# Second-half down projection (`down12`): two of the Winograd weight sums built by accumulating DMAs on the GpSimd queue, the remaining sums moved to VectorE, and the temporaries re-cut into four single slots

A Trainium2 kernel in Tile, reviewed for correctness before it was run.

## The reference

~~~python
import jax, jax.numpy as jnp
from jax import lax
import numpy as np
D_MODEL = 1024
BATCH = 1
SEQ = 1024
DEPTH = 1
DEC_BATCH = 8
DEC_SEQ = 16
PAST_LEN = 512
CHUNK = 64
MIX_WIDTH = D_MODEL
DN_WIDTH = MIX_WIDTH // 2
DN_HEADS = 4
DN_HEAD_DIM = DN_WIDTH // DN_HEADS
CONV_WIDTH = 4
CONV_CH = 3 * DN_WIDTH
POOL_WIDTH = MIX_WIDTH - DN_WIDTH
POOL_WINDOWS = (2, 4, 8, 16)
POOL_GROUPS = len(POOL_WINDOWS)
POOL_GROUP_DIM = POOL_WIDTH // POOL_GROUPS
POOL_HIST = max(POOL_WINDOWS) - 1
D_FF = 2816
N_IN = 4 * DN_WIDTH + 2 * DN_HEADS + POOL_WIDTH
EPS = 1e-6
kernel_name = "hybrid_deltanet_pool_macaron_step"
def rms_norm(x, w):
    x32 = x.astype(jnp.float32)
    y = x32 * lax.rsqrt(jnp.mean(x32 * x32, axis=-1, keepdims=True) + EPS)
    return (y * w.astype(jnp.float32)).astype(x.dtype)
def l2_norm(x):
    x32 = x.astype(jnp.float32)
    return x32 * lax.rsqrt(jnp.sum(x32 * x32, axis=-1, keepdims=True) + EPS)
def swiglu(x, w_gate, w_up, w_down):
    return (jax.nn.silu(x @ w_gate) * (x @ w_up)) @ w_down
def causal_dwconv(x, buf, w):
    L = x.shape[1]
    xpad = jnp.concatenate([buf.astype(x.dtype), x], axis=1)
    y = xpad[:, 0:L] * w[0]
    for j in range(1, CONV_WIDTH):
        y = y + xpad[:, j:j + L] * w[j]
    return y, xpad[:, -(CONV_WIDTH - 1):]
def gated_delta_rule(q, k, v, g, beta, s0, chunk):
    B, L, H, dk = q.shape
    dv = v.shape[-1]
    n = L // chunk
    f32 = jnp.float32
    def blocks(t):
        t = t.astype(f32).reshape((B, n, chunk) + t.shape[2:])
        return jnp.moveaxis(t, 2, 3)
    q, k, v, g, beta = blocks(q), blocks(k), blocks(v), blocks(g), blocks(beta)
    gc = jnp.cumsum(g, axis=-1)
    idx = jnp.arange(chunk)
    incl = idx[:, None] >= idx[None, :]
    strict = idx[:, None] > idx[None, :]
    decay = jnp.exp(jnp.where(incl, gc[..., :, None] - gc[..., None, :], -jnp.inf))
    kk = jnp.einsum('bnhid,bnhjd->bnhij', k, k)
    a_mat = jnp.where(strict, beta[..., :, None] * kk * decay, 0.0) + jnp.eye(chunk, dtype=f32)
    rhs = jnp.concatenate([v * beta[..., None], k * (beta * jnp.exp(gc))[..., None]], axis=-1)
    sol = lax.linalg.triangular_solve(a_mat, rhs, left_side=True, lower=True, unit_diagonal=True)
    u, w = sol[..., :dv], sol[..., dv:]
    qk = jnp.einsum('bnhid,bnhjd->bnhij', q, k) * decay
    g_last = gc[..., -1]
    q_dec = q * jnp.exp(gc)[..., None]
    k_dec = k * jnp.exp(g_last[..., None] - gc)[..., None]
    def step(S, xs):
        q_c, qk_c, u_c, w_c, k_c, gl = xs
        v_new = u_c - jnp.einsum('bhcd,bhde->bhce', w_c, S)
        o_c = jnp.einsum('bhcd,bhde->bhce', q_c, S) + jnp.einsum('bhij,bhje->bhie', qk_c, v_new)
        S = S * jnp.exp(gl)[..., None, None] + jnp.einsum('bhcd,bhce->bhde', k_c, v_new)
        return S, o_c
    xs = (jnp.moveaxis(q_dec, 1, 0), jnp.moveaxis(qk, 1, 0), jnp.moveaxis(u, 1, 0),
          jnp.moveaxis(w, 1, 0), jnp.moveaxis(k_dec, 1, 0), jnp.moveaxis(g_last, 1, 0))
    S, o = lax.scan(step, s0.astype(f32), xs)
    o = jnp.transpose(o, (1, 0, 3, 2, 4)).reshape(B, L, H, dv)
    return o, S
def multi_scale_pool(u, buf, w_pool, scale, pos0):
    B, L, _ = u.shape
    upad = jnp.concatenate([buf.astype(u.dtype), u], axis=1)
    cs = jnp.cumsum(upad.astype(jnp.float32), axis=1)
    cs = jnp.concatenate([jnp.zeros((B, 1, POOL_WIDTH), jnp.float32), cs], axis=1)
    pos = pos0 + jnp.arange(L)
    means = []
    for gi, win in enumerate(POOL_WINDOWS):
        sl = slice(gi * POOL_GROUP_DIM, (gi + 1) * POOL_GROUP_DIM)
        s = cs[:, POOL_HIST + 1:POOL_HIST + 1 + L, sl] - cs[:, POOL_HIST + 1 - win:POOL_HIST + 1 - win + L, sl]
        cnt = jnp.minimum(win, pos + 1).astype(jnp.float32)
        means.append(s / cnt[None, :, None])
    d = (jnp.concatenate(means, axis=-1) - u.astype(jnp.float32)).reshape(B, L, POOL_GROUPS, POOL_GROUP_DIM)
    z = jnp.einsum('blgc,gcd->blgd', d, w_pool.astype(jnp.float32)).reshape(B, L, POOL_WIDTH)
    z = z * scale.astype(jnp.float32)
    return z.astype(u.dtype), upad[:, -POOL_HIST:]
def mixer(h, w_in, conv_w, a_log, dt_bias, o_norm, w_pool, pool_scale, w_out,
          s0, conv_buf, pool_buf, pos0, chunk):
    B, L, _ = h.shape
    p = h @ w_in
    c1, c2, c3 = 3 * DN_WIDTH, 4 * DN_WIDTH, 4 * DN_WIDTH + DN_HEADS
    c4 = c3 + DN_HEADS
    qkv, gate, a, b, u = p[..., :c1], p[..., c1:c2], p[..., c2:c3], p[..., c3:c4], p[..., c4:]
    qkv, conv_new = causal_dwconv(qkv, conv_buf, conv_w)
    qkv = jax.nn.silu(qkv)
    q = qkv[..., :DN_WIDTH].reshape(B, L, DN_HEADS, DN_HEAD_DIM)
    k = qkv[..., DN_WIDTH:2 * DN_WIDTH].reshape(B, L, DN_HEADS, DN_HEAD_DIM)
    v = qkv[..., 2 * DN_WIDTH:].reshape(B, L, DN_HEADS, DN_HEAD_DIM)
    q = l2_norm(q) * (DN_HEAD_DIM ** -0.5)
    k = l2_norm(k)
    beta = jax.nn.sigmoid(b.astype(jnp.float32))
    g = -jnp.exp(a_log.astype(jnp.float32)) * jax.nn.softplus(a.astype(jnp.float32) + dt_bias.astype(jnp.float32))
    o, s_new = gated_delta_rule(q, k, v, g, beta, s0, chunk)
    o = rms_norm(o.astype(h.dtype), o_norm) * jax.nn.silu(gate.reshape(B, L, DN_HEADS, DN_HEAD_DIM))
    o = o.reshape(B, L, DN_WIDTH)
    z, pool_new = multi_scale_pool(u, pool_buf, w_pool, pool_scale, pos0)
    out = jnp.concatenate([o, z.astype(o.dtype)], axis=-1) @ w_out
    return out, s_new.astype(s0.dtype), conv_new, pool_new
def setup_inputs(seed: int = 0) -> dict:
    key = jax.random.key(seed)
    ks = jax.random.split(key, 24)
    f32 = jnp.float32
    nrm = lambda k, shape, s: jax.random.normal(k, shape, f32) * s
    dt = jnp.exp(jax.random.uniform(ks[10], (DEPTH, DN_HEADS), f32, np.log(1e-3), np.log(1e-1)))
    return {
        "x_prompt": nrm(ks[0], (BATCH, SEQ, D_MODEL), 1.0),
        "x_sample": nrm(ks[1], (DEC_BATCH, DEC_SEQ, D_MODEL), 1.0),
        "state_delta": nrm(ks[2], (DEPTH, DEC_BATCH, DN_HEADS, DN_HEAD_DIM, DN_HEAD_DIM), 0.05),
        "state_conv": nrm(ks[3], (DEPTH, DEC_BATCH, CONV_WIDTH - 1, CONV_CH), 1.0),
        "state_pool": nrm(ks[4], (DEPTH, DEC_BATCH, POOL_HIST, POOL_WIDTH), 1.0),
        "norm_ffn1": 1.0 + nrm(ks[5], (DEPTH, D_MODEL), 0.02),
        "w_ffn1_gate": nrm(ks[6], (DEPTH, D_MODEL, D_FF), D_MODEL ** -0.5),
        "w_ffn1_up": nrm(ks[7], (DEPTH, D_MODEL, D_FF), D_MODEL ** -0.5),
        "w_ffn1_down": nrm(ks[8], (DEPTH, D_FF, D_MODEL), D_FF ** -0.5),
        "norm_mix": 1.0 + nrm(ks[9], (DEPTH, D_MODEL), 0.02),
        "w_in": nrm(ks[11], (DEPTH, D_MODEL, N_IN), D_MODEL ** -0.5),
        "conv_w": nrm(ks[12], (DEPTH, CONV_WIDTH, CONV_CH), CONV_WIDTH ** -0.5),
        "a_log": jnp.log(jax.random.uniform(ks[13], (DEPTH, DN_HEADS), f32, 1.0, 16.0)),
        "dt_bias": dt + jnp.log(-jnp.expm1(-dt)),
        "o_norm": 1.0 + nrm(ks[14], (DEPTH, DN_HEAD_DIM), 0.02),
        "w_pool": nrm(ks[15], (DEPTH, POOL_GROUPS, POOL_GROUP_DIM, POOL_GROUP_DIM), POOL_GROUP_DIM ** -0.5),
        "pool_scale": 1.0 + nrm(ks[16], (DEPTH, POOL_WIDTH), 0.02),
        "w_out": nrm(ks[17], (DEPTH, MIX_WIDTH, D_MODEL), MIX_WIDTH ** -0.5),
        "norm_ffn2": 1.0 + nrm(ks[18], (DEPTH, D_MODEL), 0.02),
        "w_ffn2_gate": nrm(ks[19], (DEPTH, D_MODEL, D_FF), D_MODEL ** -0.5),
        "w_ffn2_up": nrm(ks[20], (DEPTH, D_MODEL, D_FF), D_MODEL ** -0.5),
        "w_ffn2_down": nrm(ks[21], (DEPTH, D_FF, D_MODEL), D_FF ** -0.5),
        "norm_final": 1.0 + nrm(ks[22], (D_MODEL,), 0.02),
    }
def reference(x_prompt, x_sample, state_delta, state_conv, state_pool,
              norm_ffn1, w_ffn1_gate, w_ffn1_up, w_ffn1_down, norm_mix, w_in, conv_w,
              a_log, dt_bias, o_norm, w_pool, pool_scale, w_out,
              norm_ffn2, w_ffn2_gate, w_ffn2_up, w_ffn2_down, norm_final):
    dt = x_prompt.dtype
    def layer(x, l, s0, conv_buf, pool_buf, pos0, chunk):
        x = x + 0.5 * swiglu(rms_norm(x, norm_ffn1[l]), w_ffn1_gate[l], w_ffn1_up[l], w_ffn1_down[l])
        m, s_new, conv_new, pool_new = mixer(rms_norm(x, norm_mix[l]), w_in[l], conv_w[l], a_log[l],
                                             dt_bias[l], o_norm[l], w_pool[l], pool_scale[l], w_out[l],
                                             s0, conv_buf, pool_buf, pos0, chunk)
        x = x + m
        x = x + 0.5 * swiglu(rms_norm(x, norm_ffn2[l]), w_ffn2_gate[l], w_ffn2_up[l], w_ffn2_down[l])
        return x, s_new, conv_new, pool_new
    xp = x_prompt
    p_delta, p_conv, p_pool = [], [], []
    for l in range(DEPTH):
        xp, s_new, c_new, q_new = layer(
            xp, l,
            jnp.zeros((BATCH, DN_HEADS, DN_HEAD_DIM, DN_HEAD_DIM), dt),
            jnp.zeros((BATCH, CONV_WIDTH - 1, CONV_CH), dt),
            jnp.zeros((BATCH, POOL_HIST, POOL_WIDTH), dt),
            0, CHUNK)
        p_delta.append(s_new); p_conv.append(c_new); p_pool.append(q_new)
    y_prompt = rms_norm(xp, norm_final)
    xs = x_sample
    s_delta, s_conv, s_pool = [], [], []
    for l in range(DEPTH):
        xs, s_new, c_new, q_new = layer(xs, l, state_delta[l], state_conv[l], state_pool[l],
                                        PAST_LEN, xs.shape[1])
        s_delta.append(s_new); s_conv.append(c_new); s_pool.append(q_new)
    y_sample = rms_norm(xs, norm_final)
    return (y_prompt, y_sample,
            jnp.stack(p_delta), jnp.stack(p_conv), jnp.stack(p_pool),
            jnp.stack(s_delta), jnp.stack(s_conv), jnp.stack(s_pool))
_drawn_inputs = setup_inputs
def setup_inputs(seed=0):
    import zlib
    import numpy as np
    out = dict(_drawn_inputs(seed))
    spreads = {}
    factors = {'norm_ffn1': 4.562,
     'o_norm': 8.0,
     'pool_scale': 5.667,
     'norm_ffn2': 8.0,
     'norm_final': 2.812}
    for name, (base, spread) in spreads.items():
        noise = np.random.default_rng([zlib.crc32(name.encode()), seed]).standard_normal(out[name].shape)
        drawn = base * np.exp(spread * noise) if base else spread * noise
        out[name] = __import__('jax').numpy.asarray(drawn.astype(out[name].dtype))
    for name, factor in factors.items():
        out[name] = (out[name] * factor).astype(out[name].dtype)
    return out
~~~

## The kernel before

This version passed the check below.

Parts that the change does not touch are left out, as marked.

~~~python
from contextlib import ExitStack
import concourse.bass as bass
import concourse.tile as tile
from concourse import mybir
from concourse._compat import with_exitstack
F32 = mybir.dt.float32
F32R = mybir.dt.float32r
AF = mybir.ActivationFunctionType
ALU = mybir.AluOpType
AX = mybir.AxisListType
P = 128
PRIO = 0
D = 1024
KT = D // P
DFF = 2816
NF = DFF // P
SEQ = 1024
NB, NS = 8, 16
TOK = SEQ + NB * NS
NH = 4
EPS = 1e-6
CHUNKS = [(0, 512), (512, 320), (832, 320)]
GROUPS = [(0, 4), (4, 3), (7, 4)]
ORDER = [2 * i + j for p, n in GROUPS for j in range(2) for i in range(p, p + n)]
HIST = 15
WINS = (2, 4, 8, 16)
C_ID, C_TRI, C_STRIL, C_TRIS, C_STRILS, C_BLK, C_M16, C_M32, C_M64, C_NBLK, C_LOW, C_LOWS = [i * P for i in range(12)]
C_E16 = 12 * P
C_IND = C_E16 + 16
C_REC = C_IND + 8
C_END = C_REC + 64
@with_exitstack
def trunk(ctx: ExitStack, tc: tile.TileContext, xin, s0, convst, poolst, cm_in, vec_in, small_in,
# ... lines 34 to 36 left out
    V, A, G, T, SY = nc.vector, nc.scalar, nc.gpsimd, nc.tensor, nc.sync
# ... lines 38 to 49 left out
    T = Products()
    const = ctx.enter_context(tc.tile_pool(name="const", bufs=1, side="left"))
    psum = ctx.enter_context(tc.tile_pool(name="psum", bufs=2, space=bass.MemoryType.PSUM))
    main = ctx.enter_context(tc.tile_pool(name="main", bufs=1, side="left"))
# ... lines 54 to 57 left out
    def pt(tag, shape=None):
        t = psum.tile([P, 512], F32, tag=tag, name=nm("ps_" + tag))
        return t
    vec = const.tile([P, 32 + 48 + 8 + 1], F32, tag="vec", name="vec")
    A.dma_start(vec, vec_in)
    ident = const.tile([P, P], F32, tag="ident", name="ident")
    ones = const.tile([P, P], F32, tag="ones", name="ones")
    V.memset(ones, 1.0)
    epst = const.tile([P, 1], F32, tag="epst", name="epst")
# ... lines 67 to 69 left out
    SIZE = {f"A{i}": 2048 for i in range(7)} | {f"B{i}": 2560 for i in range(7)} | {f"R{i}": 1024 for i in range(4)}
    SIZE |= {"Q": 2048} | {f"O{i}": 1024 for i in range(7)}
    SIZE |= {f"x{c}{i}": KT // 2 * n for c, (_, n) in enumerate(CHUNKS) for i in range(2)}
    def region(tag, dt=F32):
        return main.tile([P, SIZE[tag]], dt, tag=tag, name=nm(tag))
    for tag in SIZE:
        region(tag)
    X = [None] * 3
# ... lines 78 to 84 left out
    def xk(c, k):
        return X[c][k // 4][:, k % 4, :]
    class Slots:
        def __init__(self):
            self.mem, self.n = {}, {}
        def place(self, t, *items):
            o = 0
            for tag, cols, bufs in items:
# ... lines 93 to 96 left out
        def get(self, tag, *dims, slot=None):
            ring = self.mem[tag]
            if slot is None:
                slot = self.n.get(tag, 0)
                self.n[tag] = slot + 1
            size = 1
            for d in dims:
                size *= d
            t = ring[slot % len(ring)][:, :size]
            if len(dims) == 2:
                t = t.rearrange("p (a b) -> p a b", a=dims[0])
            if len(dims) == 3:
                t = t.rearrange("p (a b c) -> p a b c", a=dims[0], b=dims[1])
            return t
    W = {}
    pending = []
    def pace(ins, most=1):
        with tc.issue_after(ins):
            for _ in range(min(most, len(pending))):
                pending.pop(0)()
    def weights(raws, splits):
        W.update(raws=raws, splits=splits, i=0)
    def load_unit(src, rows=None, e=None):
        return split_unit(fetch_unit(src, rows), e)
    def fetch_unit(src, rows=None, most=1):
        i = W["i"]
        W["i"] += 1
        m = len(rows) * P if rows else src.shape[-1]
        raw = region(W["raws"][i % len(W["raws"])])[:, :m]
        if rows:
            o = 0
            while o < len(rows):
                n = 1
                while o + n < len(rows) and rows[o + n] == rows[o] + n:
                    n += 1
                ins = SY.dma_start(raw[:, o * P:(o + n) * P], src[:, rows[o] * P:(rows[o] + n) * P]).ins
# ... lines 133 to 137 left out
    def split_unit(unit, e=None):
        i, raw = unit
        m = raw.shape[-1]
        hi, lo = [region(t, F32R)[:, :m] for t in W["splits"][i % len(W["splits"])]]
        A.copy(hi, raw)
        (e or V).tensor_sub(lo, raw, hi.bitcast(F32))
# ... lines 144 to 160 left out
                V.tensor_add(acc, acc, s)
            if (k + 1) % step == 0:
                yield
        if fast:
            yield from rstd_rest(n, acc, r)
        else:
            ss = pt("d")[:, :n]
            T.matmul(ss, ones, acc, start=True, stop=True)
            A.activation(r, ss, AF.Sqrt, bias=epst, scale=1.0 / D)
            V.reciprocal(r, r)
    def rstd_rest(n, accs, r):
        if not isinstance(accs, list):
            accs = [accs]
        at = [min(i, n - P) for i in range(0, n, P)]
        ss = pt("d")[:, :len(at)]
        for i, a in enumerate(at):
            for j, acc in enumerate(accs):
                T.matmul(ss[:, i:i + 1], acc[:, a:a + P], ones[:, 0:1], start=j == 0, stop=j == len(accs) - 1)
        rt = const.tile([P, 4], F32, tag="rt", name=nm("rt"), bufs=3)[:, :len(at)]
        V.tensor_scalar(rt, ss, 1.0 / D, EPS, ALU.mult, ALU.add)
        G.tensor_tensor(rt, rt, mhalf[:, :len(at)], ALU.pow)
        yield
        pr = pt("d")[:, :n]
        for i, a in enumerate(at):
            T.matmul(pr[:, a:a + P], rt[:, i:i + 1].to_broadcast([P, P]), ident, start=True, stop=True)
        A.copy(r, pr)
        return pr
    def rstd_of(c, tmp, r, fast):
        for _ in rstd_parts(c, tmp, r, fast):
            pass
        return r
    def scale_split(c, wi, hi, lo, tiles=range(KT)):
        for k in tiles:
            w = vec[:, wi * 8 + k:wi * 8 + k + 1]
            A.mul(hi[k], xk(c, k), w)
            V.scalar_tensor_tensor(lo[k], xk(c, k), w, hi[k].bitcast(F32), ALU.mult, ALU.subtract)
    def h_tiles(c):
        n = CHUNKS[c][1]
        t = [region(f"A{i}", F32R).rearrange("p (k n) -> p k n", n=n) for i in range(4)]
        return [[t[2 * j + k // 4][:, k % 4, :] for k in range(KT)] for j in range(2)]
    STEPS = "B11 B21 T2 T1 T3 T4 B22".split()
    DOWN = "T1 B11 B21 T2 B22 T3 T4".split()
    N = CHUNKS[1][1]
    N0 = CHUNKS[0][1]
    class Blocks:
        def __init__(self, ring):
            self.gs, self.ring, self.n = Slots(), ring, 0
        def piece(self, *src, more=None):
            m = src[0].shape[-1]
            t = region(self.ring[self.n % len(self.ring)], F32R)
            self.n += 1
            hi, lo = t[:, :m], t[:, 512:512 + m]
            if len(src) == 2:
                t = self.gs.get("s", m)
                G.tensor_add(t, *src)
                src = [t]
            src = src[0]
            if more:
                G.tensor_add(more[0], src, more[1])
            Blocks.high = A.copy(hi, src).ins
            Blocks.mark = V.tensor_sub(lo, src, hi.bitcast(F32)).ins
            return [x.rearrange("p (k c) -> p k c", c=P) for x in (hi, lo)]
        def product(self, ps, w, hs, start=True, stop=True):
            (whi, wlo), (hhi, hlo) = w, hs
            for k in range(len(hhi)):
                T.matmul(ps, whi[:, k, :], hhi[k], start=start and k == 0, stop=False, skip_group_check=True)
                T.matmul(ps, whi[:, k, :], hlo[k], start=False, stop=False, skip_group_check=True)
                T.matmul(ps, wlo[:, k, :], hhi[k], start=False, stop=stop and k == len(hhi) - 1, skip_group_check=True)
    def combine(l1, l2, r1, r2, put):
        put("B11", l1)
        V.tensor_sub(l1, l1, r1)
        yield
        put("T1", l1)
        yield
        put("B21", l2)
        V.tensor_sub(r1, r2, r1)
        yield
        put("B22", r2)
        yield
        V.scalar_tensor_tensor(r2, l1, -1.0, r2, ALU.mult, ALU.subtract)
        put("T2", r2)
        yield
        put("T3", r1)
        yield
        V.scalar_tensor_tensor(l2, r2, -1.0, l2, ALU.mult, ALU.subtract)
        put("T4", l2)
        yield
    def operands(wi, op):
        ns = Slots()
        ns.place(region("B6"), ("nacc", 512, 1), ("nsq", 512, 2), ("r", 512, 1))
        def split(name, src):
            t = region(f"B{STEPS.index(name)}", F32R)[:, :8 * N].rearrange("p (s k n) -> p s k n", s=2, k=4)
            A.copy(t[:, 0], src)
            V.tensor_sub(t[:, 1], src, t[:, 0].bitcast(F32))
            op[name] = [[t[:, s, k, :] for k in range(4)] for s in range(2)]
        (l1, l2), (r1, r2) = X[1], X[2]
        for c in (1, 2):
            r = ns.get("r", N)
            for _ in rstd_parts(c, lambda tag: ns.get(tag, 512), r):
                yield
            for k in range(KT):
                V.scalar_tensor_tensor(xk(c, k), xk(c, k), vec[:, wi * 8 + k:wi * 8 + k + 1], r, ALU.mult, ALU.mult)
                if k % 4 == 3:
                    yield
        yield from combine(l1, l2, r1, r2, split)
    def gate_up(wi, wg, wu, gk, H, RB, cs, ahead, norm, x0=None):
        bl = Blocks([f"O{i}" for i in range(7)])
        gs, piece, product = bl.gs, bl.piece, bl.product
        def load(f, most=1):
            raws = gs.get("raw", 1024), gs.get("raw", 1024)
            SY.dma_start(raws[0], wg[f])
            pace(SY.dma_start(raws[1], wu[f]).ins, most)
            return [r[:, i * 512:(i + 1) * 512] for r in raws for i in range(2)]
        rows, sums = {}, []
        def gated(f, c, t):
# ... lines 276 to 279 left out
            rows.setdefault(q, {})[i] = t
            if len(rows[q]) < 4:
                return
            def put(name, src):
                j = DOWN.index(name)
                go = gs.get("go", 2, N)
                A.copy(go[:, 0], src)
                (V if name[0] == "B" else G).tensor_sub(go[:, 1], src, go[:, 0].bitcast(F32))
# ... lines 288 to 307 left out
        def temps():
            gs.place(region("x10"), ("p1", N, 4))
            gs.place(region("x11"), ("c2", N, 4))
            gs.place(region("x20", F32R), ("go", 2 * N, 2))
            gs.place(region("x21"), ("c3", N, 2), ("sum", 512, 1))
        def fifth(w):
            be, sm, c3 = pt("c")[:, :N], gs.get("sum", 512), gs.get("c3", N)
            product(be, piece(w[2], w[3], more=(sm, w[0])), op["T1"])
            A.mul(c3, be, -1.0)
            return c3, sm
        def left_gate(al, g1, g2):
            p1, ga = gs.get("p1", N), pt("b")[:, :N]
            w1 = piece(g1)
            product(al, w1, op["B11"])
            A.copy(p1, al)
            w2 = piece(g2)
            product(ga, w2, op["B21"])
            V.tensor_add(p1, p1, ga)
            A.activation(p1, p1, AF.Silu)
            return p1, w1, w2
        def right_gate(al, sm, g2, c3):
            c2, de = gs.get("c2", N), pt("d")[:, :N]
            product(al, piece(sm), op["T2"], False)
            V.tensor_sub(c2, al, c3)
            product(de, piece(sm, g2), op["B22"])
            V.tensor_add(c2, c2, de)
            A.activation(c2, c2, AF.Silu)
            return c2
        def right_up(f, al, g1, u1, c2, c3):
            product(al, piece(g1, u1), op["T3"], False)
            V.tensor_sub(c3, c3, al)
            V.tensor_mul(c2, c2, c3)
            gated(f, 2, c2)
        def left_up(f, al, w4, p1):
            product(al, w4, op["T4"], False)
            V.scalar_tensor_tensor(p1, al, -1.0, p1, ALU.mult, ALU.mult)
            gated(f, 1, p1)
        gs.place(region("Q"), ("raw", 1024, 1), ("s", 512, 2))
        for i in range(4):
            gs.place(region(f"R{i}"), ("raw", 1024, 1))
        op = {}
        build = operands(wi, op)
        def opening():
            raws = [gs.get("raw", 1024) for _ in range(4)]
            w = [[r[:, i * 512:(i + 1) * 512] for r in raws[2 * f:2 * f + 2] for i in range(2)] for f in range(2)]
            for i, (src, j) in enumerate(((wg, 0), (wu, 0), (wg, 1), (wu, 1))):
                for t in x0[1:3] if i == 1 else x0[i + (i > 0):][:1]:
                    t()
                SY.dma_start(w[0][j + 2 * (src is wu)], src[0][:, j * 512:(j + 1) * 512])
            SY.dma_start(ident, cm_in[:, :P])
            for src, raw in zip((wg, wu), raws[2:]):
                ins = SY.dma_start(raw, src[1]).ins
            pace(ins, len(pending))
            ps = [(pt("b")[:, :N0], pt("a")[:, :N0]) for _ in range(2)]
            g1, g2, u1, u2 = w[0]
            ws = []
            for i, src in enumerate((g1, u1, g2, u2)):
                scale_split(0, wi, *H, range(2 * i, 2 * i + 1))
                if i % 2 == 0:
                    ws.append(piece(src))
                scale_split(0, wi, *H, range(2 * i + 1, 2 * i + 2))
                if i % 2 == 1:
                    ws.append(piece(src))
                    product(ps[0][0], ws[i - 1], H0[i // 2], i == 1, i == 3)
                    product(ps[0][1], ws[i], H0[i // 2], i == 1, i == 3)
            done = [gated0(f, *ps[f]) for f in range(2)]
            first = Blocks.high
            for i, src in enumerate(w[1]):
                w_ = piece(src)
                if i < 3:
                    with tc.issue_after(first):
                        next(norm, None)
                product(ps[1][i // 2], w_, H0[i % 2], i % 2 == 0, i % 2 == 1)
                if i == 2:
                    for _ in norm:
# ... lines 383 to 392 left out
        for f in range(2 if x0 else 0, ahead):
            g1, g2, u1, u2 = load(f)
            pg, pu = pt("b")[:, :N0], pt("a")[:, :N0]
            done = gated0(f, pg, pu)
            product(pg, piece(g1), H0[0], True, False)
            product(pg, piece(g2), H0[1], False, True)
            next(done)
            product(pu, piece(u1), H0[0], True, False)
            next(build, None)
            product(pu, piece(u2), H0[1], False, True)
            next(done)
            next(build, None)
# ... lines 405 to 407 left out
        for f in range(ahead, NF):
            g1, g2, u1, u2 = w = load(f)
            c3, sm = fifth(w)
            al = pt("a")[:, :N]
            p1, w1, w2 = left_gate(al, g1, g2)
            pg, pu = pt("b")[:, :N0], pt("c")[:, :N0]
            done = gated0(f, pg, pu)
            product(pg, w1, H0[0], True, False)
            product(pg, w2, H0[1], False, True)
            next(done)
            step()
            c2 = right_gate(al, sm, g2, c3)
            step()
            product(pu, piece(u1), H0[0], True, False)
            step()
            right_up(f, al, g1, u1, c2, c3)
            w4 = piece(u2)
            product(pu, w4, H0[1], False, True)
            next(done)
            step()
            left_up(f, al, w4, p1)
        yield
        last = None
        nxt = None
        for f in range(ahead):
            if not nxt:
                w = load(f, 2)
                nxt = w, fifth(w)
            (g1, g2, u1, u2), (c3, sm) = nxt
            al = pt("a")[:, :N]
            p1, _, _ = left_gate(al, g1, g2)
            if last:
                left_up(last[0], last[1], piece(last[2]), last[3])
            step()
            c2 = right_gate(al, sm, g2, c3)
            step()
            if f + 1 < ahead:
                w = load(f + 1, 2)
                nxt = w, fifth(w)
            right_up(f, al, g1, u1, c2, c3)
            last = f, al, u2, p1
            step()
        left_up(last[0], last[1], piece(last[2]), last[3])
    def down0(wd, parts, beside, done):
        weights(("R0", "R1", "R2"), (("O4", "O5"), ("O6", "O0"), ("O1", "O2")))
        units = []
        for j, (home, ask, most) in enumerate(parts):
            fs = list(home)
            at = sum(len(p[0]) for p in parts[:j])
            cuts = [(i, fs[i:i + 8]) for i in range(0, len(fs), 8)]
            for d in range(0, KT, 2):
                pair = (d, d + 1)
                both = d in (0, KT - 2)
                us = [(e, i, cut) for i, cut in cuts for e in pair] if both else [(e, i, cut) for e in pair for i, cut in cuts]
                units += [(j, e, at + i, i, cut, both) for e, i, cut in us]
        todo = iter(units)
        def more(most):
            for j, d, o, i, cut, both in todo:
                raw.append(fetch_unit(wd[d][:, o * P:(o + len(cut)) * P], most=most))
                return
        raw, ps, now = [], {}, -1
        for _ in W["raws"]:
            more(0)
        left = list(units)
        while left:
            u = [left.pop(0)]
            j, d, o, i, cut, both = u[0]
            if both:
                u.append(left.pop(0))
            if j != now:
                parts[j][1]()
                now = j
            home, _, most = parts[j]
            ws = {}
            for _, d, *_ in u:
                ws[d] = split_unit(raw.pop(0))
                more(most)
                if i == 0:
                    ps[d] = pt("d")[:, :N0]
            for k, f in enumerate(cut):
                for d, (whi, wlo) in ws.items():
                    mm3(ps[d], whi[:, k, :], wlo[:, k, :], home[f][:, :N0], home[f][:, N0:], i + k == 0, i + k == len(home) - 1)
            for d in ws:
                next(beside, None)
                next(beside, None)
                if i + len(cut) == len(home):
                    V.scalar_tensor_tensor(xk(0, d), ps[d], 0.5, xk(0, d), ALU.mult, ALU.add)
                    if j == len(parts) - 1 and done:
                        done(d)
        for _ in beside:
            pass
    def down12(wd, gk, op0, beside, done):
        bl = Blocks(["O3", "O4", "O0", "O1", "O2"])
        gs, piece, product = bl.gs, bl.piece, bl.product
        for tag in ("R0", "R1", "O5", "O6"):
            gs.place(region(tag), ("raw", 1024, 1))
        def temps(tag):
            for t in ("s", "sum"):
                gs.mem.pop(t, None)
            gs.place(region(tag), ("s", 512, 2), ("sum", 512, 2))
        ops = {0: op0}
        def ask(g, tags):
            q, n = GROUPS[g]
            op = ops[g] = {}
            for j, (name, tag) in enumerate(zip(DOWN, tags)):
                t = region(tag, F32R)
                op[name] = [[t[:, (2 * k + s) * N:(2 * k + s + 1) * N] for k in range(n)] for s in range(2)]
                for k in range(n):
                    pending.append(lambda t=t, j=j, k=k: SY.dma_start(
                        t[:, 2 * k * N:2 * (k + 1) * N].bitcast(F32), gk[2][q - AHEAD // 2 + k][j]))
        def load(g, d, most):
            q, n = GROUPS[g]
            o, m = 2 * q * P, n * P
            raws = gs.get("raw", 2 * m), gs.get("raw", 2 * m)
            SY.dma_start(raws[0], wd[d][:, o:o + 2 * m])
            pace(SY.dma_start(raws[1], wd[d + 4][:, o:o + 2 * m]).ins, most)
            return [r[:, i * m:(i + 1) * m] for r in raws for i in range(2)]
        def fifth(g, d, w):
            be, sm = pt("c")[:, :N], gs.get("sum", w[0].shape[-1])
            product(be, piece(w[2], w[3], more=(sm, w[0])), ops[g]["T1"], True, False)
            add(2, d + 4, be, -0.5)
            return be, sm
        def add(c, d, ps, by=0.5):
            V.scalar_tensor_tensor(xk(c, d), ps, by, xk(c, d), ALU.mult, ALU.add)
        def ended(g, c, d):
            if g == len(GROUPS) - 1 and done:
                done(c, d)
        def left_low(g, d, al, a22):
            product(al, piece(a22), ops[g]["T4"], False)
            add(1, d + 4, al, -0.5)
            ended(g, 1, d + 4)
        temps("Q")
        units = [(g, d) for g in range(len(GROUPS)) for d in range(4)]
        nxt = last = None
        ask(1, ["A5", "A0", "A1", "A2", "A3", "A4", "A6"])
        for u, (g, d) in enumerate(units):
            if not nxt:
                w = load(g, d, 6)
                nxt = w, fifth(g, d, w)
            (a11, a12, a21, a22), (be, sm) = nxt
            op = ops[g]
            al, ga = pt("a")[:, :N], pt("b")[:, :N]
            product(al, piece(a11), op["B11"])
            add(1, d, al)
            product(ga, piece(a12), op["B21"])
            next(beside, None)
            if last:
                left_low(*last)
            if u == 4:
                ask(2, [f"B{i}" for i in range(7)])
            product(al, piece(sm), op["T2"], False)
            add(1, d, ga)
            ended(g, 1, d)
            add(2, d, al)
            product(be, piece(sm, a12), op["B22"], False)
            add(2, d, be)
            ended(g, 2, d)
            next(beside, None)
            if u + 1 < len(units):
                g2, d2 = units[u + 1]
                if g2 == 2 and g == 1:
                    temps("A5")
                w = load(g2, d2, 6 if g2 == 0 else 10)
                if g2 != g:
                    rest()
                nxt = w, fifth(g2, d2, w)
            product(al, piece(a11, a21), op["T3"], False)
            add(2, d + 4, al, -0.5)
            ended(g, 2, d + 4)
            next(beside, None)
            last = g, d, al, a22
        left_low(*last)
        for _ in beside:
            pass
    AHEAD = 8
    def half_step(wi, wg, wu, gk):
        first = wi == 0
        src = xin if first else x_keep
        x_new(0)
        x0 = []
        for k, m in ((0, 1), (1, 1), (2, 2), (4, 2), (6, 2)):
            x0.append(lambda k=k, m=m: SY.dma_start(
                X[0][k // 4][:, k % 4:k % 4 + m, :].rearrange("p k n -> p (k n)"), src[:, k * N0:(k + m) * N0]))
        H = h_tiles(0)
        cs = Slots()
        cs.place(region("A4"), ("sg", N0, 2), ("su", N0, 1), ("rb", N0, 1))
        cs.place(region("A5", F32R), ("go", 2 * N0, 2))
        ns = Slots()
        ns.place(region("A6"), ("nacc", 512, 1), ("nsq", 512, 2))
        RB = cs.get("rb", N0)
        norm = rstd_parts(0, lambda tag: ns.get(tag, 512), RB, True, 4)
        if first:
            for c in (1, 2):
                x_new(c)
                pending.append(lambda c=c: x_dma(c, xin))
        else:
            for t in x0:
                t()
            for c in (1, 2):
                x_dma(c, x_keep, True)
            scale_split(0, wi, *H)
        run = gate_up(wi, wg, wu, gk, H, RB, cs, AHEAD, norm, x0 if first else None)
        next(run)
        homes.clear()
        fetch(0, gk[0], ORDER[:14], *[f"A{i}" for i in range(7)])
        for _ in run:
            pass
        rest()
    def downs(wd, gk, src, done0=None, after=lambda c: (), done12=None):
        op0, stage = {}, []
        def first():
            for q in range(AHEAD // 2):
# ... lines 620 to 635 left out
        def ask():
# ... lines 637 to 639 left out
            for c in (1, 2):
                x_new(c)
                fetch_x(c, src)
        down0(wd, [(home, first, 0), (second, ask, 2)], sums(), done0)
        rest()
        down12(wd, gk, op0, iter(after(0)), done12)
        ends = [iter(after(c)) for c in (2, 1)]
        while ends:
            ends = [e for e in ends if next(e, e) is not e]
    homes = {}
    def fetch(c, gk, rows, *where):
        out = homes.setdefault(c, {})
        n = 2 * CHUNKS[c][1]
        left = list(rows)
        for tag in where:
            t = region(tag, F32R)
            for i in range(min(SIZE[tag] // n, len(left))):
                f = left.pop(0)
                out[f] = t[:, i * n:(i + 1) * n]
                pending.append(lambda f=f: SY.dma_start(out[f].bitcast(F32), gk[f]))
        assert not left
    def fetch_x(c, dram):
        o, n = CHUNKS[c][0] * KT, KT // 2 * CHUNKS[c][1]
# ... lines 663 to 668 left out
    downs(wd1, g_keep, xin)
    weights(("R0", "R1", "O5"), (("O2", "O3"), ("O4", "O6"), ("O0", "O1")))
    ms = Slots()
    mt = ms.get
    WIDE = HIST + 512 + NB * (HIST + NS)
    cm = region("Q")[:, :C_END]
    SY.dma_start(cm, cm_in)
    def cmat(c):
        return cm[:, c:c + P]
    ms.place(region("A4"), ("raw", WIDE, 2), ("ss", 32, 2), ("sss", 32, 2), ("ucar", 60, 1), ("cst", 288, 1))
    ms.place(region("A5"), ("Xs", 768, 1), ("DT", 512, 1), ("MV", 512, 1), ("DTs", P, 1), ("Vns", P, 1))
    ms.place(region("A6"), ("z", WIDE, 1), ("Vc", 64, 1), ("Uc", 64, 1), ("tu", 64, 1), ("wpl", P, 1), ("sso", 1, 8), ("tt", 1, 8),
             ("half", 8, 1), ("small", 8, 1), ("nega", NH, 1), ("cout", 36, 1), ("Xss", 192, 1), ("Vc", 64, 1), ("vn", P, 2),
             ("sc", 120, 2), ("av", 80, 1), ("gm", 32, 1))
    ms.place(region("R2"), ("eglS", 32, 1), ("scout", 288, 1), ("Vcs", 16, 2), ("Ucs", 16, 1), ("tus", 16, 1))
    ms.place(region("R3"), ("big", 1024, 1))
    ms.place(region("B0"), ("k", 640, 1), ("q", 640, 1), ("gate", 640, 2))
    ms.place(region("B6"), ("k", 640, 1), ("q", 640, 1), ("kd", 512, 2), ("r", P, 1), ("rs", P, 1))
    ms.place(region("B1"), ("Vn", 512, 2), ("Tt", 512, 1), ("merge", 512, 1), ("U", 512, 1))
    ms.place(region("B2"), ("U", 512, 1), ("v", 640, 1), ("rstd", 640, 1), ("S", P, 5), ("vns", P, 1))
    ms.place(region("B3", F32R), ("ozh", 640, 1), ("ozl", 640, 1), ("omh", 640, 1), ("oml", 640, 1))
    ms.place(region("B5"), ("vs", 512, 2), ("AT", 512, 2), ("osb", P, 4))
    rb = mt("rstd", 640)
    small = mt("small", 8)
# ... lines 693 to 708 left out
    wab = const.tile([P, KT, 16], F32R, tag="wab", name="wab")
    A.copy(wab[:, :, 0:8], wabr)
    V.tensor_sub(wab[:, :, 8:16], wabr, wab[:, :, 0:8].bitcast(F32))
    S = [None] * NH
# ... lines 713 to 715 left out
    R = [mt("big", 512), rb[:, :320], rb[:, 320:]]
    ROWS = ((0, 1, 2, 0), (1, 0, 2, 1))
    def mix_block(blk, hb, extra, zrow):
# ... lines 719 to 721 left out
        H = [hb[c] for c in chunks]
        RS = R[0] if blk == 0 else rb
# ... lines 724 to 732 left out
        def decays():
# ... lines 734 to 751 left out
            V.tensor_add(b_, av[:, :, 4:8], av[:, :, 12:16])
            V.tensor_tensor(a_, a_, bc(small[:, 0:NH]), ALU.add)
            e_ = col(2)
            V.scalar_tensor_tensor(e_, a_, -1.0, a_, ALU.mult, ALU.min)
            A.activation(e_, e_, AF.Exp)
            A.activation(e_, e_, AF.Ln, bias=1.0)
            V.scalar_tensor_tensor(a_, a_, 0.0, e_, ALU.max, ALU.add)
            V.tensor_tensor(a_, a_, bc(nega), ALU.mult)
            A.activation(b_, b_, AF.Exp, scale=-1.0)
            V.tensor_scalar(b_, b_, 1.0, None, ALU.add)
            V.reciprocal(b_, b_)
            yield 7
# ... lines 764 to 800 left out
        def conv_proj(j, h):
# ... lines 802 to 814 left out
            for t in range(1, 4):
                V.scalar_tensor_tensor(y[:, :512], raw[:, t:t + 512], cw[:, t:t + 1], y[:, :512], ALU.mult, ALU.add)
            G.tensor_copy(cout[:, ti, :], raw[:, 512:515])
            if blk == 1:
                ys = y[:, 512:640].rearrange("p (b t) -> p b t", b=NB)
                A.mul(ys, sv[:, :, 0:16], cw[:, 0:1])
                for t in range(1, 4):
                    V.scalar_tensor_tensor(ys, sv[:, :, t:t + 16], cw[:, t:t + 1], ys, ALU.mult, ALU.add)
                G.tensor_copy(scout[:, ti], sv[:, :, 16:19])
            A.activation(y[:, :nt], y[:, :nt], AF.Silu)
# ... lines 825 to 847 left out
        def prework(h, q, k, v, samp):
            c0, n, u0 = (512, 1, 4) if samp else (0, 4, 0)
            tri = cmat(C_TRIS if samp else C_TRI)
            low = cmat(C_LOWS if samp else C_LOW)
            kc = [k[:, c0 + u * P:c0 + (u + 1) * P] for u in range(n)]
            qc = [q[:, c0 + u * P:c0 + (u + 1) * P] for u in range(n)]
# ... lines 854 to 867 left out
            DT = get("DT", n, P)
            for u in range(n):
                i = (u0 + u) * 4 + h
                V.scalar_tensor_tensor(DT[:, u], pg[:, u], gc[:, i:i + 1], low, ALU.subtract, ALU.min)
            A.activation(DT, DT, AF.Exp)
            A.activation(U, pg, AF.Exp)
            V.tensor_scalar(ssk, ssk, EPS, None, ALU.add)
            V.reciprocal(c_, ssk)
            V.tensor_tensor(c_, c_, beta[:, u0:u0 + n, h], ALU.mult)
# ... lines 877 to 898 left out
            G.tensor_tensor(qv, qv, U, ALU.mult)
            V.tensor_scalar(epsq, ssq, EPS, P * EPS, ALU.add, ALU.mult)
            yield 1.5
            pv = p3(n)
# ... lines 903 to 908 left out
            Vc = get("Vc", n, 16)
            V.tensor_reduce(Vc, DT.rearrange("p u (b i) -> p u i b", b=8), AX.X, ALU.add)
            return dict(kc=kc, qc=qc, kd=kd, vs=vs, AT=AT, c=c_, epsq=epsq, n=n, u0=u0, c0=c0, Vn=Vn, Vc=Vc, U=U)
        def inverse(pw):
# ... lines 913 to 933 left out
            for m in range(15):
                w = 15 - m
                if n == 1:
                    V.scalar_tensor_tensor(Uc[:, 0, m + 1:], xrow(0, m), Uc[:, 0, m:m + 1], Uc[:, 0, m + 1:], ALU.mult, ALU.add)
                else:
                    V.tensor_tensor(tu[:, :n, :w], xrow(slice(None), m), Uc[:, :, m:m + 1].to_broadcast([P, n, w]), ALU.mult)
                    V.tensor_tensor(Uc[:, :, m + 1:], Uc[:, :, m + 1:], tu[:, :n, :w], ALU.add)
            U = pw["U"]
            for u in range(n):
# ... lines 943 to 992 left out
        def out_unit(h, pw, u, po, gate):
# ... lines 994 to 996 left out
            A.copy(osb, po)
            V.scalar_tensor_tensor(t, sso, 1.0 / P, pw["epsq"][:, u:u + 1], ALU.mult, ALU.add)
            G.tensor_tensor(t, t, half[:, 4:5], ALU.pow)
            A.mul(osb, osb, t)
# ... lines 1001 to 1006 left out
        def chain(h, pw, gate):
            n = pw["n"]
            done = []
            for u in range(n):
# ... lines 1011 to 1014 left out
                else:
                    pk = pt("c")[:, :P]
                    T.matmul(pk, pw["kc"][u], Sh, start=True, stop=True)
                    r = mt("r", P)
                    V.scalar_tensor_tensor(r, pk, negegc[:, i:i + 1], pw["vs"][:, u], ALU.mult, ALU.add)
                yield 0.5
                pv = pt("c")[:, :P]
# ... lines 1022 to 1030 left out
                else:
                    V.scalar_tensor_tensor(Sn, Sh, egl[:, i:i + 1], pS, ALU.mult, ALU.add)
                po = pt("c")[:, :P]
                if Sh is not None:
# ... lines 1035 to 1048 left out
        def chain_sample(h, pw, gate):
# ... lines 1050 to 1064 left out
            r = mt("rs", P)
            V.scalar_tensor_tensor(r, pk, negegc[:, i:i + 1], pw["vs"][:, 0], ALU.mult, ALU.add)
            yield 0.5
            pv = pt("c")[:, :P]
# ... lines 1069 to 1102 left out
        def means(g):
# ... lines 1104 to 1122 left out
            for src, base, dst, L in parts:
# ... lines 1124 to 1126 left out
                while w_ < win_:
                    have -= w_
                    V.tensor_tensor(buf[:, :, :have], cur[:, :, w_:w_ + have], cur[:, :, :have], ALU.add)
                    cur, w_ = buf, 2 * w_
                sm = cur[:, :, have - L:have]
                if blk == 0:
                    rec = cm[:, C_REC + g * 16:C_REC + g * 16 + 16]
                    V.tensor_tensor(sm[:, 0, 0:16], sm[:, 0, 0:16], rec, ALU.mult)
                V.scalar_tensor_tensor(dst, sm, 1.0 / win_, src[:, :, HIST:], ALU.mult, ALU.subtract)
            wpl = mt("wpl", P)
            SY.dma_start(wpl, wpool_in[g])
# ... lines 1138 to 1218 left out
    def spill():
        x_dma(0, x_keep, True)
        kept.update(ms_extra(region("x00"), 640))
        xs = region("x01")
        ms.place(xs, ("S8", 1024, 1), ("kds", P, 2), ("vss", P, 2), ("ATs", P, 2), ("Us", P, 2))
        yield 0
    def task(name):
# ... lines 1226 to 1275 left out
    urgent.sort(key=lambda n: (n[0], rank[n[1]], n[2]))
    assert not [n for n in fill if n not in names] and len(set(fill)) == len(fill)
    T.t = 0.0
    done, live = {}, {}
    cur = None
    left = list(urgent)
    while left or fill or live or cur:
        for n in [n for n in left if all(i in done for i in after[n])]:
            left.remove(n)
            live[n] = [max([done[i] for i in after[n]] + [0]), None]
        if cur is None and fill and all(i in done for i in after[fill[0]]):
# ... lines 1287 to 1294 left out
        else:
            raise AssertionError((left[:9], fill[:3]))
        T.t = max(T.t, e[0])
        if e[1] is None:
# ... lines 1299 to 1319 left out
    def square(c, d):
        n = CHUNKS[c][1]
        if not squares:
            nt[0] = Slots()
            nt[0].place(region("R3"), ("nacc", 512, 1), ("nsq", 512, 1))
        if c and 1 not in nt:
            nt[1] = nt[2] = Slots()
# ... lines 1327 to 1379 left out
_OUTS = [("y", (P, KT * TOK)), ("pdelta", (NH, P, P)), ("pconv", (P, 36)), ("ppool", (P, 60)),
         ("sdelta", (NH, P, NB * P)), ("sconv", (P, 12 * NB * 3)), ("spool", (4, P, NB * HIST))]
def kernel(**inputs):
# ... lines 1383 to 1418 left out
    args = [nc.dram_tensor(k, v.shape, mybir.dt.from_np(v.dtype), kind="ExternalInput").ap() for k, v in arrays.items()]
    args += [nc.dram_tensor("out_" + k, s, F32, kind="ExternalOutput").ap() for k, s in _OUTS]
    args.append(nc.dram_tensor("x_keep", (P, KT * TOK), F32, kind="Internal").ap())
    n0, n = CHUNKS[0][1], CHUNKS[1][1]
    args += [nc.dram_tensor(f"g_keep{i}", shape, F32, kind="Internal").ap()
# ... lines 1424 to 1442 left out
~~~

## The change

The down projection for chunks 1 and 2 uses a Winograd-style product that needs the weight sums a21+a22, a11+a21+a22, a11+a12+a21+a22-type combinations and a11+a21. This version lets the DMA engines build a21+a22 (`low`) and a21+a11 (`left`) straight from DRAM: a plain load, followed by a second load into the same tile with `accum_op=ALU.add`. `Blocks` gains an engine argument, so the adds that remain in `down12` run on VectorE, and the code of `down12` itself uses GpSimd only to issue DMAs. The 2048-column temporary region is divided into one slot each for `s`, `sum`, `low` and `left`, and `left` is requested one unit ahead of its use.

~~~diff
--- before.py
+++ after.py
@@ -202,22 +202,22 @@
     DOWN = "T1 B11 B21 T2 B22 T3 T4".split()
     N = CHUNKS[1][1]
     N0 = CHUNKS[0][1]
     class Blocks:
-        def __init__(self, ring):
-            self.gs, self.ring, self.n = Slots(), ring, 0
+        def __init__(self, ring, e=G):
+            self.gs, self.ring, self.n, self.e = Slots(), ring, 0, e
         def piece(self, *src, more=None):
             m = src[0].shape[-1]
             t = region(self.ring[self.n % len(self.ring)], F32R)
             self.n += 1
             hi, lo = t[:, :m], t[:, 512:512 + m]
             if len(src) == 2:
                 t = self.gs.get("s", m)
-                G.tensor_add(t, *src)
+                self.e.tensor_add(t, *src)
                 src = [t]
             src = src[0]
             if more:
-                G.tensor_add(more[0], src, more[1])
+                self.e.tensor_add(more[0], src, more[1])
             Blocks.high = A.copy(hi, src).ins
             Blocks.mark = V.tensor_sub(lo, src, hi.bitcast(F32)).ins
             return [x.rearrange("p (k c) -> p k c", c=P) for x in (hi, lo)]
         def product(self, ps, w, hs, start=True, stop=True):
@@ -496,16 +496,16 @@
                         done(d)
         for _ in beside:
             pass
     def down12(wd, gk, op0, beside, done):
-        bl = Blocks(["O3", "O4", "O0", "O1", "O2"])
+        bl = Blocks(["O3", "O4", "O0", "O1", "O2"], V)
         gs, piece, product = bl.gs, bl.piece, bl.product
         for tag in ("R0", "R1", "O5", "O6"):
             gs.place(region(tag), ("raw", 1024, 1))
         def temps(tag):
-            for t in ("s", "sum"):
+            for t in ("s", "sum", "low", "left"):
                 gs.mem.pop(t, None)
-            gs.place(region(tag), ("s", 512, 2), ("sum", 512, 2))
+            gs.place(region(tag), ("s", 512, 1), ("sum", 512, 1), ("low", 512, 1), ("left", 512, 1))
         ops = {0: op0}
         def ask(g, tags):
             q, n = GROUPS[g]
             op = ops[g] = {}
@@ -520,12 +520,22 @@
             o, m = 2 * q * P, n * P
             raws = gs.get("raw", 2 * m), gs.get("raw", 2 * m)
             SY.dma_start(raws[0], wd[d][:, o:o + 2 * m])
             pace(SY.dma_start(raws[1], wd[d + 4][:, o:o + 2 * m]).ins, most)
-            return [r[:, i * m:(i + 1) * m] for r in raws for i in range(2)]
+            low = summed("low", m, wd[d + 4][:, o:o + m], wd[d + 4][:, o + m:o + 2 * m])
+            return [r[:, i * m:(i + 1) * m] for r in raws for i in range(2)] + [low]
+        def summed(tag, m, one, other):
+            t = gs.get(tag, m)
+            G.dma_start(t, one)
+            G.dma_start(t, other, accum_op=ALU.add)
+            return t
+        def left_sum(g, d):
+            q, n = GROUPS[g]
+            o, m = 2 * q * P, n * P
+            return summed("left", m, wd[d + 4][:, o:o + m], wd[d][:, o:o + m])
         def fifth(g, d, w):
             be, sm = pt("c")[:, :N], gs.get("sum", w[0].shape[-1])
-            product(be, piece(w[2], w[3], more=(sm, w[0])), ops[g]["T1"], True, False)
+            product(be, piece(w[4], more=(sm, w[0])), ops[g]["T1"], True, False)
             add(2, d + 4, be, -0.5)
             return be, sm
         def add(c, d, ps, by=0.5):
             V.scalar_tensor_tensor(xk(c, d), ps, by, xk(c, d), ALU.mult, ALU.add)
@@ -542,10 +552,11 @@
         ask(1, ["A5", "A0", "A1", "A2", "A3", "A4", "A6"])
         for u, (g, d) in enumerate(units):
             if not nxt:
                 w = load(g, d, 6)
+                left = left_sum(g, d)
                 nxt = w, fifth(g, d, w)
-            (a11, a12, a21, a22), (be, sm) = nxt
+            (a11, a12, a21, a22, _), (be, sm) = nxt
             op = ops[g]
             al, ga = pt("a")[:, :N], pt("b")[:, :N]
             product(al, piece(a11), op["B11"])
             add(1, d, al)
@@ -570,9 +581,11 @@
                 w = load(g2, d2, 6 if g2 == 0 else 10)
                 if g2 != g:
                     rest()
                 nxt = w, fifth(g2, d2, w)
-            product(al, piece(a11, a21), op["T3"], False)
+            product(al, piece(left), op["T3"], False)
+            if u + 1 < len(units):
+                left = left_sum(*units[u + 1])
             add(2, d + 4, al, -0.5)
             ended(g, 2, d + 4)
             next(beside, None)
             last = g, d, al, a22
~~~

## The check

The check is the build for the chip, then a run in the instruction-level simulator with its race detector on. The run must end, and the outputs must be finite and agree with the reference within bounds. The ways it can end:

A. it passes
B. a data race: two accesses to the same memory (SBUF, PSUM or DRAM) that nothing orders, a PSUM bank conflict among them
C. a semaphore race: a wait that different increments can meet, or an increment or clear that is not ordered with a wait and can change what the wait sees
D. deadlock or hang: instructions wait on each other for ever, whether the build finds the cycle, the simulator stops, or the run times out
E. NaN or inf turns up in an output or on the way
F. wrong values: finite, but they differ from the reference by more than the check allows
G. a read of memory that was never written or still holds another tile's data, or an access out of bounds
H. the build refuses the kernel: no space, an operand or instruction that the hardware rules do not allow, or a check of the builder such as low-precision accumulation
I. the chip stops the program with an error

## The review, before the run

**Accumulating pair (most risk).** `summed` issues `G.dma_start(t, one)` and then `G.dma_start(t, other, accum_op=ALU.add)`. The Trainium skill's DMA page says that two DMAs on one queue are not ordered by the queue, so the second must wait for the first one's completion semaphore. Both name the same `t` as output. That is a write-after-write on one tile, and the framework turns it into a wait. The readers in `piece` (`A.copy(hi, src)`, `V.tensor_sub(lo, ...)`, `self.e.tensor_add(more[0], src, more[1])`) depend on the accumulating write. The issuing engine is legal because accumulation needs the GpSimd path. Data is F32 on both sides, with no cast.

**Values.** `raws[0]` holds a11, a12 and `raws[1]` holds a21, a22.
- `low` adds `wd[d + 4][:, o:o + m]` and `[o + m:o + 2 * m]`, which is a21+a22, the old `piece(w[2], w[3])`.
- `more=(sm, w[0])` still gives a11+a21+a22.
- `left` is a21+a11, the old `piece(a11, a21)`.
- The five-way unpack matches the longer list returned by `load`.

**Slots.** Four slots of 512 make 2048 columns, exactly `SIZE["Q"]` and `SIZE["A5"]`. Group widths are m = 512, 384, 512, so every view fits. `temps` pops all four names, so no stale ring survives the move to A5.

**Single slots against program order.**
- `sum`: unit u reads it in `piece(sm)` and `piece(sm, a12)`, both before `fifth(g2, d2, w)` writes the next one. Safe.
- `s`: only `piece(sm, a12)` uses it now, once per unit. Safe.
- `low`: read in `fifth(u)`, rewritten by `load` for u+1 later. Safe.
- `left`: read in `piece(left)`, rewritten by `left_sum(*units[u + 1])` two lines below. The first unit gets its own call; the last unit requests none. Twelve requests, twelve uses.

**Move from Q to A5.** At unit (1,3), `temps("A5")` runs before `piece(left)`, so the handle still points into Q. No visible line between them makes a new Q tile, and later Q tiles wait for that read. The new A5 tile displaces group 1's `T1` operand, last read by `fifth(1, 3)` during unit (1,2). The next `left` is requested after the move and lands in A5.

**Deadlock.** The first writer of the new Q and A5 tiles becomes a GpSimd DMA. The accesses to the old tiles that it waits for stand earlier in program order. `pace` closes before `summed`, so no extra issue edge reaches the new DMAs.

**Scope.** `e=G` is evaluated in the class body inside `trunk`, where `G` exists. `gate_up` keeps its engine through the default.

**PSUM and numerics.** Banks, start flags and product order are unchanged. The sums remain single fp32 additions. No slot is read before it is written.

**Least trusted: SBUF reserve for software descriptors.** The `SIZE` regions total 54784 columns, or 214 KiB per partition. The Trainium skill's SBUF page gives 224 KiB active and about 208 KiB after the default 16 KiB descriptor scratch. The earlier version built, so the reserve must already be reduced, in lines not shown. These new DMAs are software-generated and need that reserve. Each plain 128-partition transfer needs about nine 16-byte descriptors per engine and side, about 144 bytes, so a few KiB is ample. A reserve of zero could make the build refuse. No visible line closes this; none of the DMAs shown in the earlier version runs on GpSimd.

Chances: A 63%, B 9%, C 2%, D 4%, E 1%, F 3%, G 2%, H 15%, I 1%.

Forecast: A.

## The result

The version passed the check. It also gave the right result on a Trainium2 chip.

## An earlier try

An earlier version of this change gave wrong values:

~~~text
output 0 (1, 1024, 1024): relative error 8.619e-01 (under 2e-2 is asked for); farthest at (0, 742, 751): -10.702591896057129 for 9.245831489562988
output 1 (8, 16, 1024): relative error 1.262e+00 (under 2e-2 is asked for); farthest at (4, 8, 648): -15.759577751159668 for 4.889146327972412
output 2 (1, 1, 4, 128, 128): relative error 1.136e+00 (under 2e-2 is asked for); farthest at (0, 0, 1, 61, 124): 1.8900965452194214 for 0.1782309114933014
output 3 (1, 1, 3, 1536): relative error 9.669e-01 (under 2e-2 is asked for); farthest at (0, 0, 1, 1130): 2.0585529804229736 for -1.618391513824463
output 4 (1, 1, 15, 512): relative error 9.572e-01 (under 2e-2 is asked for); farthest at (0, 0, 1, 287): 2.6382389068603516 for -2.270293712615967
output 5 (1, 8, 4, 128, 128): relative error 1.131e+00 (under 2e-2 is asked for); farthest at (0, 6, 3, 109, 124): -0.03109823167324066 for 1.6918580532073975
output 6 (1, 8, 3, 1536): relative error 9.531e-01 (under 2e-2 is asked for); farthest at (0, 4, 0, 983): -1.680362582206726 for 2.5038936138153076
output 7 (1, 8, 15, 512): relative error 9.567e-01 (under 2e-2 is asked for); farthest at (0, 0, 1, 169): -1.9345005750656128 for 2.1843342781066895
~~~

From that version to this one:

~~~diff
--- before.py
+++ after.py
@@ -515,24 +515,29 @@
                 for k in range(n):
                     pending.append(lambda t=t, j=j, k=k: SY.dma_start(
                         t[:, 2 * k * N:2 * (k + 1) * N].bitcast(F32), gk[2][q - AHEAD // 2 + k][j]))
         def load(g, d, most):
             q, n = GROUPS[g]
             o, m = 2 * q * P, n * P
             raws = gs.get("raw", 2 * m), gs.get("raw", 2 * m)
             SY.dma_start(raws[0], wd[d][:, o:o + 2 * m])
             pace(SY.dma_start(raws[1], wd[d + 4][:, o:o + 2 * m]).ins, most)
-            low, left = gs.get("low", m), gs.get("left", m)
-            G.dma_start(low, wd[d + 4][:, o:o + m])
-            G.dma_start(low, wd[d + 4][:, o + m:o + 2 * m], accum_op=ALU.add)
-            G.dma_start(left, wd[d + 4][:, o:o + m])
-            G.dma_start(left, wd[d][:, o:o + m], accum_op=ALU.add)
-            return [r[:, i * m:(i + 1) * m] for r in raws for i in range(2)] + [low, left]
+            low = summed("low", m, wd[d + 4][:, o:o + m], wd[d + 4][:, o + m:o + 2 * m])
+            return [r[:, i * m:(i + 1) * m] for r in raws for i in range(2)] + [low]
+        def summed(tag, m, one, other):
+            t = gs.get(tag, m)
+            G.dma_start(t, one)
+            G.dma_start(t, other, accum_op=ALU.add)
+            return t
+        def left_sum(g, d):
+            q, n = GROUPS[g]
+            o, m = 2 * q * P, n * P
+            return summed("left", m, wd[d + 4][:, o:o + m], wd[d][:, o:o + m])
         def fifth(g, d, w):
             be, sm = pt("c")[:, :N], gs.get("sum", w[0].shape[-1])
             product(be, piece(w[4], more=(sm, w[0])), ops[g]["T1"], True, False)
             add(2, d + 4, be, -0.5)
             return be, sm
         def add(c, d, ps, by=0.5):
             V.scalar_tensor_tensor(xk(c, d), ps, by, xk(c, d), ALU.mult, ALU.add)
         def ended(g, c, d):
             if g == len(GROUPS) - 1 and done:
@@ -542,20 +547,21 @@
             add(1, d + 4, al, -0.5)
             ended(g, 1, d + 4)
         temps("Q")
         units = [(g, d) for g in range(len(GROUPS)) for d in range(4)]
         nxt = last = None
         ask(1, ["A5", "A0", "A1", "A2", "A3", "A4", "A6"])
         for u, (g, d) in enumerate(units):
             if not nxt:
                 w = load(g, d, 6)
+                left = left_sum(g, d)
                 nxt = w, fifth(g, d, w)
-            (a11, a12, a21, a22, _, left), (be, sm) = nxt
+            (a11, a12, a21, a22, _), (be, sm) = nxt
             op = ops[g]
             al, ga = pt("a")[:, :N], pt("b")[:, :N]
             product(al, piece(a11), op["B11"])
             add(1, d, al)
             product(ga, piece(a12), op["B21"])
             next(beside, None)
             if last:
                 left_low(*last)
             if u == 4:
@@ -571,18 +577,20 @@
             if u + 1 < len(units):
                 g2, d2 = units[u + 1]
                 if g2 == 2 and g == 1:
                     temps("A5")
                 w = load(g2, d2, 6 if g2 == 0 else 10)
                 if g2 != g:
                     rest()
                 nxt = w, fifth(g2, d2, w)
             product(al, piece(left), op["T3"], False)
+            if u + 1 < len(units):
+                left = left_sum(*units[u + 1])
             add(2, d + 4, al, -0.5)
             ended(g, 2, d + 4)
             next(beside, None)
             last = g, d, al, a22
         left_low(*last)
         for _ in beside:
             pass
     AHEAD = 8
     def half_step(wi, wg, wu, gk):
~~~

## Which parts matter

Each of these was run through the same check:

- the change without its part at lines 215 to 215 (from `G.tensor_add(t, *src)`) of the kernel before: passed the check

## Why

**The single `left` slot.** This is the tight place, and the earlier try decides it. `temps` cuts one region into `("s", 512, 1), ("sum", 512, 1), ("low", 512, 1), ("left", 512, 1)`. That fills 2048 columns, so `left` has no second buffer. `Slots.get` returns a view into an existing region and makes no new tile. A handle taken for one unit therefore shows whatever was last written there.

In the earlier try, `load` filled both `low` and `left`. In the loop, `w = load(g2, d2, ...)` for the next unit stands before the `op["T3"]` product of the current unit. Every access was ordered, but in the wrong sequence: the T3 product read the next unit's a21+a11.

The units are u = 0–3 for group 0, 4–7 for group 1 and 8–11 for group 2. Unit 7 escapes, because `temps("A5")` runs before its `load`, so the new sum lands in A5 while the old view still points into Q. Unit 11 loads nothing. By this count ten of twelve units were wrong.

The error stays in `al`. It enters chunk 2 through `add(2, d + 4, al, -0.5)` and then chunk 1 through `left_low`. The first `downs` feeds the mixer, which fits the large errors in all eight outputs. The values were finite and wrong, and no race was reported.

The accepted version moves only this. `left = left_sum(*units[u + 1])` now follows `product(al, piece(left), op["T3"], False)`. The new load must wait for the reads in `piece(left)`, and each unit sees its own sum. There is one request under `if not nxt` in the first trip and eleven after T3 products, for twelve uses.

**`low`, `sum` and `s` in one slot each.**
- `low` may stay in `load`, because `fifth(g2, d2, w)` reads it right after that call and nothing reads it later.
- `sum` is last read by `piece(sm, a12)`, which stands before the next `fifth`.
- `s` has one user left in `down12`, the same `piece(sm, a12)`.

Moving the next `fifth` above the T2 or B22 product would repeat the earlier fault with `sum` (not run).

**The accumulating pair.** `G.dma_start(t, one)` and `G.dma_start(t, other, accum_op=ALU.add)` write the same view. The Trainium skill's page "DMA: Bandwidth & Descriptors" says that a shared queue does not order such a pair and that the issuer must wait for the first completion. The code has no explicit wait; the framework derives it from the two accesses to `t`. The race detector's silence and the right result on the chip agree with that. Accumulation is legal only from the GpSimd queue, which is the queue used.

**The move from Q to A5.** `temps` now pops all four names, so later requests go to A5. The A5 tile it displaces held group 1's `T1` operand, last read by `fifth(1, 3)` during unit 6.

**The engine switch.** With the two-source add left on `G.tensor_add(t, *src)`, the kernel also passed. Moving that add to VectorE is not what keeps the result right.

**Not settled.** The size of the descriptor reserve is not shown. The regions take 214 KiB per partition, and the pass shows only that the new DMAs fit. No run removed the wait between the accumulating pair.

## On a chip

A simulator pass does not show how real DMA engines time the accumulating DMA against the first load; the Trainium skill's DMA page says nothing holds the bytes between an accumulate's read and its write, and asks for a wait on the earlier DMA's semaphore. Here the version also gave the right result on a Trainium2 chip. How often it was run there is not shown.

## The review in hindsight

The forecast was right. The step that decided it was "`left`: read in `piece(left)`, rewritten by `left_sum(*units[u + 1])` two lines below", together with the count "Twelve requests, twelve uses". The earlier try failed on exactly that order, with the rewrite inside `load` and so ahead of the read. The passage on unit (1,3) was also right that the handle still points into Q.

One thing was left out. The review placed "SBUF reserve for software descriptors" as least trusted and gave H 15%, which is fair, since no visible line settles it. The place with least slack was the single `left` slot, where moving one call across one product breaks the result. The review cleared it rightly from the printed order, but did not say that a wrong order there would give finite wrong values with no race reported.

## What to carry to other kernels

When buffers are reduced to one slot each while the next trip's loads are issued ahead, list every read of a slot in code order and check that the refill stands after the last one. A ring that hands out views of one region gives no fresh tile, so a refill placed too early is ordered faithfully, and the earlier try showed the outcome: finite wrong values. When a DMA accumulates into bytes that another DMA has just written, look for what makes it wait for the first completion, since the Trainium skill's DMA page says the queue does not.
